# A change to a kernel

A Trainium2 kernel in Tile. Each change is traced through the code before it is run; then its result is given, and at the end why.

## The inputs

From the reference program:

~~~python
D_MODEL = 2048
BATCH = 1
SEQ = 256
DEPTH = 2
N_MIXERS = 2
N_A = (DEPTH + 1) // 2
N_B = DEPTH // 2
S5_WIDTH = D_MODEL
S5_GROUP = 16
S5_GROUPS = S5_WIDTH // S5_GROUP
S5_STATE = 64
S5_DT_MIN = 1e-3
S5_DT_MAX = 1e-1
LRU_WIDTH = ((4 * D_MODEL // 3 + 255) // 256) * 256
LRU_BLOCKS = 16
LRU_BLOCK = LRU_WIDTH // LRU_BLOCKS
LRU_C = 8.0
CONV_WIDTH = 4
FFN_HIDDEN = ((8 * D_MODEL // 3 + 255) // 256) * 256
N_MOD = 6
EPS = 1e-6
kernel_name = "adaln_hybrid_s5_rglru_swiglu"
~~~

The reference program's inputs, by name, type and shape:

~~~text
x: float32 [1, 256, 2048]
c: float32 [1, 2048]
norm_g: float32 [2, 2, 2048]
w_ada: float32 [2, 2048, 12288]
b_ada: float32 [2, 12288]
s5_w_in: float32 [1, 2048, 2048]
s5_lam_re: float32 [1, 128, 64]
s5_lam_im: float32 [1, 128, 64]
s5_log_dt: float32 [1, 128]
s5_b_re: float32 [1, 128, 64, 16]
s5_b_im: float32 [1, 128, 64, 16]
s5_c_re: float32 [1, 128, 16, 64]
s5_c_im: float32 [1, 128, 16, 64]
s5_d: float32 [1, 2048]
s5_w_glu: float32 [1, 2048, 4096]
lru_w_in: float32 [1, 2048, 5632]
lru_conv_w: float32 [1, 4, 1, 2816]
lru_conv_b: float32 [1, 2816]
lru_w_rg: float32 [1, 16, 176, 176]
lru_b_rg: float32 [1, 2816]
lru_w_ig: float32 [1, 16, 176, 176]
lru_b_ig: float32 [1, 2816]
lru_lam: float32 [1, 2816]
lru_w_out: float32 [1, 2816, 2048]
ffn_w_gu: float32 [2, 2048, 11264]
ffn_w_down: float32 [2, 5632, 2048]
final_g: float32 [2048]
~~~

## The kernel

This version passes the check below. Parts that the changes do not touch are left out, as marked.

~~~python
import math
from contextlib import ExitStack
import numpy as np
import concourse.bass as bass
import concourse.tile as tile
from concourse import mybir
from concourse._compat import with_exitstack
from concourse.masks import make_identity
F32 = mybir.dt.float32
F32R = mybir.dt.float32r
I32 = mybir.dt.int32
AF = mybir.ActivationFunctionType
ALU = mybir.AluOpType
ADD, SUB, MUL = ALU.add, ALU.subtract, ALU.mult
PSUM = bass.MemoryType.PSUM
P = 128
T = 256
MAGIC = 12582912.0
LOG2E = 1.4426950408889634
LN2_HI = 0.693359375
LN2_LO = -2.12194440e-4
TWO_PI_A = 6.28125
TWO_PI_B = 0.0019350051879882812
TWO_PI_C = 2.0 * math.pi - TWO_PI_A - TWO_PI_B
PI_LIM = 3.1415925
def bc(ap, axis, n):
    ap = ap.unsqueeze(axis)
    shape = list(ap.shape)
    shape[axis] = n
    return ap.to_broadcast(shape)
# ... lines 31 to 54 left out
class S5:
    def __init__(self, nc, const, gen, ps, lam, bcd, ident):
        self.nc, self.const, self.gen, self.ps = nc, const, gen, ps
        self.lam, self.bcd, self.ident = lam, bcd, ident
        self.work = None
        self.gt = {}
        self.bct = {}
    def load(self):
        self.lam_t = self.const.tile([P, 4, 64], F32, name="s5lam")
        self.nc.sync.dma_start(self.lam_t, self.lam)
    def load_bc(self, t):
        if t < 16:
            bct = self.gen.tile([P, 4, 4, 16], F32, tag="bct", bufs=2, name=f"bct{t}")
            (self.nc.scalar if self.work else self.nc.sync).dma_start(bct, self.bcd[t])
            self.bct[t] = bct
    def prep(self, w):
        nc, c = self.nc, self.const
        v, s = nc.vector, nc.scalar
        N = 64
        lr, li, ldt = (self.lam_t[:, i] for i in range(3))
        self.dsk = self.lam_t[:, 3]
        self.ag = c.tile([P, 2, N, 4], F32, name="s5ag")
        self.al = c.tile([P, 3, N, 5], F32, name="s5al")
        self.dec = c.tile([P, N], F32, name="s5dec")
        self.ph = c.tile([P, 2, 2, N, 8], F32, name="s5ph")
        self.gs = c.tile([P, 2, 4, 4, 32], F32, name="s5gs")
        self.ls = [c.tile([P, 2, 4, 5, 32], F32, name=f"s5ls{i}") for i in range(4)]
        self.d0 = [c.tile([P, 4, 64], F32, name=f"s5d0{i}") for i in range(2)]
        self.T = [c.tile([P, 4, 4, 32], F32, name=f"s5T{i}") for i in range(3)]
        self.id4 = c.tile([P, 32], F32, name="s5id")
# ... lines 85 to 93 left out
        def one(nm):
            return w.tile([P, N], F32, tag=nm, name=nm)
        def two(nm):
            return w.tile([P, 2, N], F32, tag=nm, name=nm)
        mm = w.tile([P, 2, N, 4], F32, name="prm")
        nn = w.tile([P, 2, N, 4], F32, name="prn")
# ... lines 100 to 103 left out
            def wide(x):
                if not k:
                    return bc(x, 1, 2)
                return bc(x, 2, k)
# ... lines 108 to 116 left out
        def normalise(a):
            m = mm[:, :, :, 0]
            v.tensor_tensor(m, a, a, MUL)
            v.tensor_tensor(m[:, 0], m[:, 0], m[:, 1], ADD)
            v.tensor_scalar(m[:, 0], m[:, 0], -0.5, 1.5, MUL, ADD)
            v.tensor_tensor(a, a, bc(m[:, 0], 1, 2), MUL)
# ... lines 123 to 136 left out
        s.activation(hs, r, AF.Sin, scale=0.5)
# ... lines 138 to 201 left out
    def gen_gl(self, t):
# ... lines 203 to 208 left out
        B = [bct[:, i] for i in range(2)]
        C = [bct[:, 2 + i] for i in range(2)]
        m = [g.tile([P, 4, 5, 16], F32, tag=f"gm{i}", bufs=1, name=f"gm{i}_{t}") for i in range(2)]
        def prod(out, a, pw, n):
            e.tensor_tensor(out[:, :, 0:n], bc(a, 2, n), bc(pw, 3, 16), MUL)
# ... lines 214 to 219 left out
        for (x, pr, pi, dst, n, op1, pi2, op2) in (
                (C, alr, ali, self.ls[t % 4], 5, SUB, aln, SUB),
                (B, agr[:, :, 0:3], agi[:, :, 0:3], self.gs, 3, SUB, agi[:, :, 0:3], ADD)):
# ... lines 223 to 228 left out
    def gen_p(self, t):
# ... lines 230 to 233 left out
        pt = g.tile([P, 2, 4, 8, 8], F32, tag="pt", bufs=3, name=f"pt{t}")
# ... lines 235 to 237 left out
        for i in range(2):
            if self.work:
                pm = self.work.tile([P, 2, 4, 8, 8], F32, tag="sm", bufs=1, name=f"pm{i}_{t}")
            else:
                pm = g.tile([P, 2, 4, 128], F32, tag="G", bufs=2, name=f"pm{i}_{t}")
# ... lines 243 to 249 left out
    def gen2(self, t):
# ... lines 251 to 256 left out
        def tr(i):
            if i == 0:
                d["G"] = g.tile([P, 2, 4, 128], F32, tag="G", bufs=2, name=f"G{t}")
            pg = self.ps.tile([P, 4, 128], F32, tag="pg", bufs=1, name=f"pg{t}_{i}")
            for r in range(4):
                nc.tensor.transpose(pg[:, r], gs[:, i, r], self.ident)
            nc.scalar.activation(d["G"][:, i], pg, AF.Copy)
        def tt():
            d["tp"] = pt = self.ps.tile([P, 4, 32], F32, tag="pt", bufs=1, name=f"pt{t}")
            for i in range(2):
                for r in range(4):
                    nc.tensor.matmul(pt[32 * r:32 * r + 32], gs[:, i, r, 3], ls[:, i, r, 0:4], start=(i == 0),
                                     stop=(i == 1), tile_position=(0, 32 * r), skip_group_check=True)
            nc.vector.scalar_tensor_tensor(pt[:, 0], self.id4, self.dsk[:, 4 * t:4 * t + 1], pt[:, 0], MUL, ADD)
        def ev(q):
            for r in range(4):
                nc.scalar.activation(T4[32 * q:32 * q + 32, r, q:4], d["tp"][32 * r:32 * r + 32, 0:4 - q], AF.Copy)
        return [lambda: tr(0), tt, lambda: tr(1), lambda: [ev(q) for q in range(4)]]
    def u2(self, t, u):
        nc = self.nc
        U = self.work.tile([P, 4, 64], F32, tag="U2", bufs=3, name=f"U2_{t}")
        for r in range(4):
            for q in range(4):
                nc.scalar.activation(U[32 * q:32 * q + 32, r], u[32 * r:32 * r + 32, 64 * q:64 * q + 64], AF.Copy)
        self.gt[t]["U"] = U
    def states(self, t):
        if t < 0:
            return [lambda: None] * 5
        nc, w = self.nc, self.work
        v = nc.vector
        d = self.gt[t]
        G, U = d["G"], d["U"]
        st = {}
        def mm(i, rr):
            if i == 0 and rr == 0:
                st["pv"] = self.ps.tile([P, 2, 4, 64], F32, tag="pv", bufs=1, name=f"pv{t}")
            for r in (rr, rr + 1):
                nc.tensor.matmul(st["pv"][:, i, r], G[:, i, r], U[:, r], start=True, stop=True)
        def chain():
            pt = d["pt"].rearrange("p i r a b -> p i (r a b)")
            d0 = d["d0"].rearrange("p r n -> p (r n)")
            vv = st["pv"].rearrange("p i r n -> p i (r n)")
            def wt(nm):
                return w.tile([P, 2, T], F32, tag=nm, bufs=1, name=f"{nm}_{t}")
# ... lines 301 to 307 left out
            S = w.tile([P, 2, 4, 64], F32, tag="S", bufs=2, name=f"S_{t}")
# ... lines 309 to 313 left out
            d["S"] = S
        return [lambda i=i, r=r: mm(i, r) for i in range(2) for r in (0, 2)] + [chain]
    def outs(self, t, done):
        if t < 0:
            return [lambda: None] * 5
        nc = self.nc
        d = self.gt[t]
        ls = self.ls[t % 4]
        st = {}
        def out(r):
            U, S, T4 = d["U"], d["S"], d["T"]
            if r == 0:
                st["py"] = self.ps.tile([P, 4, 64], F32, tag="py", bufs=1, name=f"py{t}")
            py = st["py"]
            nc.tensor.matmul(py[:, r], T4[:, r], U[:, r], start=True, stop=False, skip_group_check=True)
            for j in range(2):
                nc.tensor.matmul(py[:, r, 1:64], ls[:, j, r, 1:5], S[:, j, r, 0:63],
                                 start=False, stop=(j == 1), skip_group_check=True)
        def fin(q):
            for r in range(4):
                done(t, r, q, st["py"][32 * q:32 * q + 32, r])
            if q == 3:
                del self.gt[t]
        return [lambda r=r: out(r) for r in range(4)] + [lambda: [fin(q) for q in range(4)]]
class Stream:
    def __init__(self, nc, raw, spl, items, nraw, npiece, cond, condz, ones, raw_mod):
        self.nc, self.raw, self.spl = nc, raw, spl
        self.items, self.nraw, self.npiece = items, nraw, npiece
        self.cond, self.condz, self.ones, self.mod = cond, condz, ones, raw_mod
        self.loaded = 0
        self.done = 0
        self.tiles = {}
        self.pieces = []
        self.live = 0
        self.part = 0
        self.ps = self.ew = None
        self.bank = None
        self.rows = None
        self.late = False
    def load(self, upto):
        while self.loaded < min(upto, len(self.items)):
            kind, ap, n = self.items[self.loaded]
            t = self.raw.tile([P, 2048], F32, tag="raw", name=f"raw{self.loaded}")
            nk = n if kind == "w" else 16
            self.nc.sync.dma_start(t[:, 0:nk * P], ap)
            self.tiles[self.loaded] = t
            self.loaded += 1
    def step(self):
        nc = self.nc
        i = self.done
        self.load(i + self.nraw)
        kind, _, n = self.items[i]
        t = self.tiles[i]
        if kind != "w":
            getattr(self, "ada_" + kind)(t, n)
            self.done += 1
            return
        h = (n + 1) // 2
        a, b = ((0, h), (h, n))[self.part]
        k = b - a
        wh = self.spl.tile([P, 8, P], F32R, tag="wh", name=f"wh{i}_{a}")
        wl = self.spl.tile([P, 8, P], F32R, tag="wl", name=f"wl{i}_{a}")
        src = t[:, a * P:b * P]
        dh = wh[:, 0:k].rearrange("p k m -> p (k m)")
        nc.scalar.activation(dh, src, AF.Copy)
        nc.vector.tensor_tensor(wl[:, 0:k].rearrange("p k m -> p (k m)"), src, dh.bitcast(F32), SUB)
        for j in range(k):
            self.pieces.append((wh[:, j], wl[:, j], j == k - 1))
        self.live += 1
        self.part += 1
        if self.part == 2:
            self.part = 0
            self.done += 1
    def ada_a(self, t, n):
        self.nc.vector.tensor_tensor_reduce(t, t, self.cond, 1.0, 0.0, MUL, ADD, self.mod[:, n:n + 1])
    def ada_p(self, t, n):
        nc = self.nc
        q = n % 4
        if q == 0:
            self.bank = self.ps.tile([P, 512], F32, tag="pa", bufs=1, name=f"pa{n}")
        for c in range(4):
            nc.tensor.matmul(self.bank[32 * c:32 * c + 32], self.condz[:, 4 * q + c], t[:, 512 * c:512 * c + 512],
                             start=(q == 0), stop=(q == 3), tile_position=(0, 32 * c), skip_group_check=True)
        if q == 1:
            self.rows_out()
        if q == 3:
            rows = self.ew.tile([P, 512], F32, tag="par", bufs=1, name=f"par{n}")
            nc.scalar.activation(rows, self.bank, AF.Copy)
            self.rows = (rows, n)
    ada_q = ada_p
    def cols(self, dst, src):
        if self.late:
            self.nc.vector.tensor_copy(dst, src)
        else:
            self.nc.scalar.activation(dst, src, AF.Copy)
    def rows_out(self):
        if self.rows:
            nc, (rows, n) = self.nc, self.rows
            pc = self.ps.tile([P, 4], F32, tag="pc", bufs=1, name=f"pc{n}")
            for j in range(4):
                nc.tensor.matmul(pc[:, j:j + 1], rows[:, j * P:j * P + P], self.ones[:, 0:1], start=True, stop=True)
            self.cols(self.mod[:, n - 3:n + 1], pc)
            self.rows = None
    def fill(self, n):
        while n and self.done < len(self.items) and self.items[self.done][0] == "q":
            self.step()
            n -= 1
    def upto(self, n):
        while self.done < n:
            self.step()
    def ahead(self, n=1000):
        while n and self.done < len(self.items):
            kind = self.items[self.done][0]
            if kind == "q" or kind == "w" and self.live >= self.npiece:
                return
            self.step()
            n -= 1
    def next(self):
        if not self.pieces:
            self.ahead()
        self.cur = self.pieces.pop(0)
        return self.cur[0], self.cur[1]
    def used(self):
        if self.cur[2]:
            self.live -= 1
            self.ahead()
    def take(self, n):
        while len(self.pieces) < n:
            self.step()
        out, self.pieces = self.pieces[:n], self.pieces[n:]
        return out
    def free(self, n):
        self.live -= n
        self.ahead()
class Model:
    def __init__(self, ctx, tc, d, out):
        self.ctx, self.tc, self.nc, self.d, self.out = ctx, tc, tc.nc, d, out
        self.side = []
    def pump(self, n=1):
        while self.side and n:
            try:
                next(self.side[0])
                n -= 1
            except StopIteration:
                self.side.pop(0)
    def mac(self, bank, w, x, first, last):
        mm = self.nc.tensor.matmul
        wh, wl = w
        if first:
            mm(bank, wh, x, start=True, stop=False, skip_group_check=True)
            mm(bank[:, 0], wl, x[:, 0], start=False, stop=False, skip_group_check=True)
        else:
            mm(bank[:, 0], wl, x[:, 0], start=False, stop=False, skip_group_check=True)
            mm(bank, wh, x, start=False, stop=last, skip_group_check=True)
    def product(self, ps, rhs, nk, name):
        bank = self.bank(ps, name)
        for k in range(nk):
            self.mac(bank, self.st.next(), rhs(k), k == 0, k == nk - 1)
            self.st.used()
        return bank
    def product2(self, banks, rhs, nk=16, n=16, after={}, lead=0):
        w = [[], []]
        for k in range(nk + lead):
            if k < nk and k % n == 0:
                t = self.st.take(2 * n)
                w[0] += t[:n]
                w[1] += t[n:]
            for i, j in ((0, k), (1, k - lead)):
                if 0 <= j < nk:
                    self.mac(banks[i], w[i][j][0:2], rhs(j), j == 0, j == nk - 1)
                    if w[i][j][2]:
                        self.st.free(1)
            for f in after.get(k, ()):
                f()
    def bank(self, ps, name):
        return ps.tile([P, 2, T], F32, tag="mm", name=name)
    def halves(self, pool, bank, dst, name):
        nc = self.nc
        lo = pool.tile([P, T], F32, tag="evlo", bufs=2, name=f"lo_{name}")
        nc.scalar.activation(lo, bank[:, 1], AF.Copy)
        nc.vector.tensor_tensor(dst, bank[:, 0], lo, ADD)
    def split(self, dst, src):
        self.nc.scalar.activation(dst[:, 0], src, AF.Copy)
        self.nc.vector.tensor_tensor(dst[:, 1], src, dst[:, 0].bitcast(F32), SUB)
    def mods(self, layer, which):
        b = layer * 96 + which * 16
        m = self.mod[:, b:b + 16]
        self.nc.vector.tensor_tensor(m, self.modr[:, b:b + 16], self.bada[:, b:b + 16], ADD)
        return m
    def scale(self, layer, which):
        sc = self.mods(layer, 3 * which + 1)
        self.sh = self.mods(layer, 3 * which)
        self.gsc = self.gscs[:, layer, which]
        self.nc.vector.scalar_tensor_tensor(self.gsc, sc, 1.0, self.ng[:, 2 * layer + which], ADD, MUL)
    def sq_add(self, k, e=None):
        nc = self.nc
        e = e or nc.vector
        if k == 0:
            nc.scalar.activation(self.acc, self.X[:, k], AF.Square)
            return
        sq = self.sqp.tile([P, T], F32, tag="sq", bufs=2, name=f"sq{k}")
        nc.scalar.activation(sq, self.X[:, k], AF.Square)
        if k < 15:
            e.tensor_tensor(self.acc, self.acc, sq, ADD)
        self.sq = sq
    def norm_stat(self, ps, name):
        nc = self.nc
        var = self.sqp.tile([P, 2], F32, tag="var", bufs=1, name=f"var_{name}")
        rs = self.sqp.tile([P, 2], F32, tag="rs", bufs=1, name=f"rs_{name}")
        bank = self.bank(ps, f"nrm_{name}")
        for h in range(2):
            nc.tensor.matmul(bank[:, 0, h:h + 1], self.acc[:, h * P:h * P + P], self.ones[:, 0:1],
                             start=(h == 0), stop=False, skip_group_check=True)
        yield
        for h in range(2):
            nc.tensor.matmul(bank[:, 0, h:h + 1], self.sq[:, h * P:h * P + P], self.ones[:, 0:1],
                             start=False, stop=(h == 1), skip_group_check=True)
        nc.vector.tensor_scalar(var, bank[:, 0, 0:2], 1.0 / 2048.0, 1e-6, MUL, ADD)
        nc.gpsimd.tensor_tensor(rs, var, self.mhalf, ALU.pow)
        yield
        bank = self.bank(ps, f"nrb_{name}")
        for h in range(2):
            nc.tensor.matmul(bank[:, 0, h * P:h * P + P], rs[:, h:h + 1].to_broadcast([P, P]), self.ident,
                             start=True, stop=True)
        self.rs = bank[:, 0]
    def norm_apply(self, rs, name):
        nc, st = self.nc, self.st
        ts = {}
        def scaled(k):
            ts[k] = self.ew.tile([P, T], F32, tag="nt1", bufs=4, name=f"nt{name}_{k}")
            nc.scalar.activation(ts[k], self.X[:, k], AF.Copy, scale=self.gsc[:, k:k + 1])
        rsb = self.ew.tile([P, T], F32, tag="rsb", bufs=1, name=f"rsb_{name}")
        for k in (1, 3, 5):
            scaled(k)
        nc.scalar.activation(rsb, rs, AF.Copy)
        def norm(k):
            if k >= 16:
                return
            if k % 2:
                nc.gpsimd.tensor_tensor(ts[k], ts[k], rsb, MUL)
            else:
                ts[k] = self.ew.tile([P, T], F32, tag="nt0", bufs=2, name=f"nt{name}_{k}")
                nc.vector.scalar_tensor_tensor(ts[k], self.X[:, k], self.gsc[:, k:k + 1], rs, MUL, MUL)
            nc.scalar.activation(self.H[:, k, 0], ts[k], AF.Identity, bias=self.sh[:, k:k + 1])
        def low(k):
            nc.vector.scalar_tensor_tensor(self.H[:, k, 1], ts[k], self.sh[:, k:k + 1],
                                           self.H[:, k, 0].bitcast(F32), ADD, SUB)
        norm(0)
        norm(1)
        norm(2)
        scaled(7)
        for k in range(0, 16, 2):
            low(k)
            norm(k + 3)
            norm(k + 4)
            low(k + 1)
            if k + 9 < 16:
                scaled(k + 9)
            if k == 4:
                st.fill(4)
    def modulate(self, ps, name):
        st = self.st
        stat = self.norm_stat(ps, name)
        next(stat)
        st.fill(1)
        next(stat)
        st.fill(1)
        next(stat, None)
        st.fill(1)
        self.norm_apply(self.rs, name)
        banks = [self.bank(ps, f"{name}_first{i}") for i in range(2)]
        self.product2(banks, self.rhs_h)
        st.rows_out()
        return banks
    def rhs_h(self, k):
        return self.H[:, k]
    def ffn(self, layer, perm, nxt):
        nc, tc = self.nc, self.tc
        with ExitStack() as c:
            hp = c.enter_context(tc.tile_pool(name=f"ffn{layer}", bufs=1))
# ... lines 594 to 596 left out
            hid = hp.tile([P, 22, 2, T], F32R, name=f"hid{layer}")
            for half in range(2):
                for j in range(22):
                    nm = f"{layer}_{half}_{j}"
                    if j == 0 and half == 0:
                        bg, bu = first
                    else:
                        bg = self.product(ps, self.rhs_h, 16, f"g{nm}")
                        bu = self.product(ps, self.rhs_h, 16, f"u{nm}")
                    g = hp.tile([P, T], F32, tag="g", bufs=2, name=f"gs{nm}")
                    u = hp.tile([P, T], F32, tag="u", bufs=2, name=f"us{nm}")
                    self.halves(hp, bg, g, f"g{nm}")
                    nc.scalar.activation(g, g, AF.Silu)
                    self.halves(hp, bu, u, f"u{nm}")
                    nc.vector.tensor_tensor(u, g, u, MUL)
                    self.split(hid[:, j], u)
                    self.pump()
                if half == 0:
                    g2 = self.mods(layer, 5)
                elif nxt:
                    self.scale(*nxt)
                for m in range(16):
                    nm = f"{layer}_{half}_{m}"
                    bd = self.product(ps, lambda k: hid[:, k], 22, f"d{nm}")
                    if half == 1 and m:
                        self.sq_add(m - 1)
                    x = self.X[:, m]
                    t = hp.tile([P, T], F32, tag="dt", bufs=2, name=f"dt{nm}")
                    gm = g2[:, m:m + 1]
                    nc.vector.scalar_tensor_tensor(t, bd[:, 1], gm, x, MUL, ADD)
                    if perm and half == 1:
                        nc.vector.scalar_tensor_tensor(
                            x.rearrange("p (m q) -> p q m", q=4), bd[:, 0].rearrange("p (q m) -> p q m", q=4), gm,
                            t.rearrange("p (q m) -> p q m", q=4), MUL, ADD)
                    else:
                        nc.vector.scalar_tensor_tensor(x, bd[:, 0], gm, t, MUL, ADD)
                    self.pump()
                if half == 1:
                    self.sq_add(15)
    def s5_layer(self):
        nc, tc, d = self.nc, self.tc, self.d
        st = self.st
        Y = self.X
        with ExitStack() as c:
            const = c.enter_context(tc.tile_pool(name="s5c", bufs=1))
            gen = c.enter_context(tc.tile_pool(name="s5g", bufs=1))
            s5ps = c.enter_context(tc.tile_pool(name="s5ps", bufs=1, space=PSUM))
            mm = c.enter_context(tc.tile_pool(name="s5mm", bufs=2, space=PSUM))
            s5 = S5(nc, const, gen, s5ps, d["s5lam"], d["s5bc"], self.ident)
            s5.load()
            st.load(NRAW)
            nc.sync.dma_start(self.ng, d["gains"])
            nc.sync.dma_start(self.bada, d["bada"])
# ... lines 650 to 652 left out
            def ready(a, b):
                for m in (0, 16):
                    nc.vector.tensor_tensor(self.mod[:, m + a:m + b], self.modr[:, m + a:m + b],
                                            self.bada[:, m + a:m + b], ADD)
                self.sh, self.gsc = self.mod[:, 0:16], self.gscs[:, 0, 0]
                nc.vector.scalar_tensor_tensor(self.gsc[:, a:b], self.mod[:, 16 + a:16 + b], 1.0,
                                               self.ng[:, 0, a:b], ADD, MUL)
            def low(k):
                nc.vector.tensor_tensor(self.H[:, k, 1], nts[k % 8], self.H[:, k, 0].bitcast(F32), SUB)
            def norm(a, b):
                for k in range(a, b):
                    x, gsc, sh = self.X[:, k], self.gsc[:, k:k + 1], self.sh[:, k:k + 1]
                    nc.scalar.activation(self.H[:, k, 0], x, AF.Identity, bias=sh, scale=gsc)
                    (nc.gpsimd if k % 2 else nc.vector).tensor_scalar(nts[k % 8], x, gsc, sh, MUL, ADD)
                    if k > a:
                        low(k - 1)
                low(b - 1)
            stat = self.norm_stat(mm, "s5")
            with tc.tile_pool(name="s5prep", bufs=1) as pw:
                prep = s5.prep(pw)
                for i in range(18):
                    st.step()
                    if i == 3:
                        nc.sync.dma_start(self.X, d["x"])
                    for _ in range(2):
                        next(prep, None)
                    if i >= 10:
                        self.sq_add(2 * i - 20, nc.gpsimd)
                        self.sq_add(2 * i - 19, nc.gpsimd)
                for _ in prep:
                    pass
            next(stat)
            st.step()
            next(stat)
            s5.gen_gl(0)
            s5.gen_p(0)
            s5.work = c.enter_context(tc.tile_pool(name="s5w", bufs=1))
            nts = [s5.work.tile([P, 2, T], F32, tag=nm, bufs=n, name=f"{nm}{i}_n")
                   for nm, n in (("S", 2), ("sm", 1), ("sn", 1)) for i in range(n)]
            nts = [t[:, i] for t in nts for i in range(2)]
            for i in range(19, 28):
                st.step()
                if i == 21:
                    next(stat, None)
                    for k in range(16):
                        nc.vector.tensor_tensor(self.X[:, k], self.X[:, k], self.rs, MUL)
                if i == 25:
# ... lines 700 to 702 left out
                    s5.gen_gl(1)
            st.late = True
            st.step()
            st.step()
            def into(bank, k):
                wh, wl = st.next()
                h = self.H[:, k]
                nc.tensor.matmul(bank, wh, h[:, 0], start=(k == 0), stop=False)
                nc.tensor.matmul(bank, wh, h[:, 1], start=False, stop=False)
                nc.tensor.matmul(bank, wl, h[:, 0], start=False, stop=(k == 15))
            def in_bank(t):
                return mm.tile([P, 2, T], F32, tag="mm", name=f"in{t}")[:, 0]
# ... lines 715 to 719 left out
            norm(4, 8)
            st.step()
            ready(8, 12)
            norm(8, 12)
            st.step()
            for k in range(7):
                into(bank, k)
                st.used()
            st.step()
            g = s5.gen2(1)
            for k in range(7, 12):
                into(bank, k)
                if k > 7:
                    st.used()
                if k == 8:
                    g[0]()
# ... lines 736 to 741 left out
            st.live -= 1
            st.ahead()
            def gelu(t, r, q, py):
                nc.scalar.activation(Y[32 * r:32 * r + 32, t, 64 * q:64 * q + 64], py, AF.Gelu_apprx_tanh)
            late = []
            cut = [0]
            def upto(n):
                for k in range(cut[0], n):
                    self.split(self.H[:, k], Y[:, k])
                cut[0] = max(n, cut[0])
            for t in range(16):
                o, a, g = s5.outs(t - 2, gelu), s5.states(t - 1), s5.gen2(t + 1) if t else g
                fill = {0: late, 3: a[0:2], 4: a[2:4], 5: a[4:], 6: o[0:1], 7: o[1:2], 8: o[2:3], 9: o[3:4],
                        10: o[4:], 11: g[0:1], 12: g[1:2], 13: g[2:3]}
                if t == 0:
                    fill = {}
                else:
                    bank = in_bank(t)
                if t == 15:
                    fill[8] = fill.pop(5) + fill[8]
                late = g[3:]
                for k in range(0 if t else 12, 16):
                    into(bank, k)
                    if t == 15 and k == 15:
                        s5.u2(t, bank)
                    st.used()
                    if t == 15 and 3 < k < 11:
                        upto(k - 3)
                    for f in fill.get(k, ()):
# ... lines 771 to 778 left out
            def rhs(k):
                if k < 14:
                    upto(14)
                return self.H[:, k]
            out14, st15, out15 = s5.outs(14, gelu), s5.states(15), s5.outs(15, gelu)
            after = {3: st15, 5: out14 + [lambda: upto(15)], 13: out15 + [lambda: upto(16), st.rows_out]}
            banks = [mm.tile([P, 2, T], F32, tag="mm", name=f"glu{i}") for i in range(2)]
            self.product2(banks, rhs, after=after, lead=4)
            g1 = self.mods(0, 2)
            v, g = self.acc, s5.work.tile([P, 2, T], F32, tag="sm", bufs=1, name="gg0")
            lo = s5.work.tile([P, 2, T], F32, tag="sn", bufs=1, name="lo0")
            for i, o in enumerate((v, g[:, 0])):
                nc.scalar.activation(lo[:, i], banks[i][:, 1], AF.Copy)
                nc.vector.tensor_tensor(o, banks[i][:, 0], lo[:, i], ADD)
            nc.scalar.activation(g[:, 0], g[:, 0], AF.Sigmoid)
            nc.vector.scalar_tensor_tensor(v, v, g1[:, 0:1], g[:, 0], MUL, MUL)
    def glu(self):
        nc, ps, d, g1 = self.nc, self.ps, self.d, self.mod[:, 32:48]
        with self.tc.tile_pool(name="glu", bufs=1) as wk:
            nc.scalar.dma_start(self.X, d["x"])
            V, G = {}, {}
            def gate(m):
                if m:
                    nc.scalar.activation(G[m], G[m], AF.Sigmoid)
            def add(m):
                if m:
                    nc.vector.scalar_tensor_tensor(V[m], V[m], g1[:, m:m + 1], G.pop(m), MUL, MUL)
                nc.vector.tensor_tensor(self.X[:, m], self.X[:, m], V.pop(m), ADD)
            V[0] = self.acc
            for m in range(1, 16):
                bv = self.product(ps, self.rhs_h, 16, f"v{m}")
                if m > 1:
                    self.sq_add(m - 2)
                gate(m - 1)
                V[m] = wk.tile([P, T], F32, tag="v", bufs=2, name=f"vv{m}")
                self.halves(wk, bv, V[m], f"v{m}")
                bg = self.product(ps, self.rhs_h, 16, f"gt{m}")
                if m == 15:
                    self.scale(0, 1)
                add(m - 1)
                G[m] = wk.tile([P, T], F32, tag="g", bufs=2, name=f"gg{m}")
                self.halves(wk, bg, G[m], f"gt{m}")
            gate(15)
            self.sq_add(14)
            add(15)
            self.sq_add(15)
    def lru_prep(self, const, pw):
        nc, d, v = self.nc, self.d, self.nc.vector
        self.prm = prm = const.tile([P, 8, 22], F32, name="lrup")
        nc.sync.dma_start(prm, d["lruv"])
        self.nh = const.tile([P, 2, 22], F32, name="lrunh")
        self.hb = const.tile([P, 2, 22], F32, name="lruhb")
        yield
        v.tensor_scalar(self.hb, prm[:, 5:7], 0.5, None, MUL)
        lam = prm[:, 7]
        z, w, q, sm, a = (pw.tile([P, 22], F32, name=f"lp{i}") for i in range(5))
        v.tensor_scalar(z, lam, -1.0, None, MUL)
        v.tensor_tensor(a, lam, z, ALU.min)
        yield from exp_ops(nc, [pw.tile([P, 22], F32, name=f"lex{i}") for i in range(7)], w, a)
        v.tensor_scalar(q, w, 2.0, None, ADD)
        v.reciprocal(q, q)
        v.tensor_tensor(w, w, q, MUL)
        v.tensor_tensor(q, w, w, MUL)
        yield
        v.tensor_scalar(sm, q, 1.0 / 17, None, MUL)
        for i in range(15, 1, -2):
            v.scalar_tensor_tensor(sm, sm, 1.0 / i, q, ADD, MUL)
        yield
        v.tensor_scalar(sm, sm, 1.0, 2.0, ADD, MUL)
        v.tensor_tensor(sm, sm, w, MUL)
        v.scalar_tensor_tensor(sm, z, 0.0, sm, ALU.max, ADD)
        v.tensor_scalar(self.nh[:, 0], sm, -2.0, None, MUL)
        v.tensor_scalar(self.nh[:, 1], sm, -4.0, None, MUL)
    def lru_layer(self):
        nc, tc, d = self.nc, self.tc, self.d
        v, s, e = nc.vector, nc.scalar, nc.gpsimd
        with ExitStack() as c:
            big = c.enter_context(tc.tile_pool(name="lrub", bufs=1))
            ps = self.ps
            prm = self.prm
            xb = big.tile([P, 22, T], F32, name="xb")
            xr = [big.tile([P, T + 4], F32, name=f"xr{i}") for i in range(2)]
            for i in range(2):
                v.memset(xr[i][:, 0:4], 0.0)
            with tc.tile_pool(name="lrun", bufs=1) as nw:
                self.ew = nw
                first = self.modulate(ps, "lru")
            rps = c.enter_context(tc.tile_pool(name="lrurps", bufs=2, space=PSUM))
            wk = c.enter_context(tc.tile_pool(name="lruw", bufs=1))
            offs = [0]
            for j in range(22):
                offs.append(offs[-1] + len(lru_ks(j)))
            wri = {}
            def load_ri(j):
                if j < 22:
                    n = offs[j + 1] - offs[j]
                    wri[j] = wk.tile([P, 4, 2, P], F32, tag="wri", bufs=2, name=f"wri{j}")
                    nc.sync.dma_start(wri[j][:, 0:n], d["lruri"][:, offs[j]:offs[j + 1]])
            load_ri(0)
            load_ri(1)
            R = [dict() for _ in range(22)]
            G = [dict() for _ in range(22)]
            def wt(nm, j, bufs):
                return wk.tile([P, T], F32, tag=nm, bufs=bufs, name=f"{nm}{j}")
            def r0(j):
                ks = lru_ks(j)
                w = wri.pop(j)
                R[j]["ps"] = rps.tile([P, 2, T], F32, tag="ri", bufs=2, name=f"ri{j}")
                for i in range(2):
                    for a, k in enumerate(ks):
                        nc.tensor.matmul(R[j]["ps"][:, i], w[:, a, i], xb[:, k],
                                         start=(a == 0), stop=(a == len(ks) - 1))
                load_ri(j + 2)
            def r1(j):
                r = R[j]
                for nm in ("tr", "ti", "tau", "ex"):
                    r[nm] = wt(nm, j, 4 if nm != "tr" else 2)
                for i, nm in enumerate(("tr", "ti")):
                    s.activation(r[nm], r["ps"][:, i], AF.Tanh, bias=self.hb[:, i, j:j + 1], scale=0.5)
                for i, (nm, f) in enumerate((("tau", AF.Tanh), ("ex", AF.Exp))):
                    n = self.nh[:, i, j:j + 1]
                    s.activation(r[nm], r["tr"], f, bias=n, scale=n)
            def r2(j):
                r = R[j]
                r["a"] = wt("av", j, 4)
                tau, ex, a = r["tau"], r["ex"], r["a"]
                v.tensor_scalar(ex, ex, 0.5, 0.5, MUL, ADD)
                v.scalar_tensor_tensor(r["ti"], r["ti"], 1.0, xb[:, j], ADD, MUL)
                v.scalar_tensor_tensor(a, tau, -1.0, ex, ADD, MUL)
                v.scalar_tensor_tensor(ex, a, 2.0, ex, ADD, MUL)
                v.scalar_tensor_tensor(a, tau, 1.0, ex, ADD, MUL)
            def r3(j):
                if j % 2 == 0:
                    return
                for i in (j - 1, j):
                    s.activation(R[i]["tau"], R[i]["tau"], AF.Sqrt, scale=-1.0)
                for i in (j - 1, j):
                    r = R[i]
                    e.tensor_tensor(r["ti"], r["ti"], r["ex"], MUL)
                    e.tensor_tensor(r["tau"], r["tau"], r["ti"], MUL)
            def r4(j):
                if j % 2 == 0:
                    return
                for i in (j - 1, j):
                    v.tensor_tensor_scan(xb[:, i], R[i]["a"], R[i]["tau"], 0.0, MUL, ADD)
                    R[i].clear()
            def g0(j):
                G[j]["ps"] = self.product(ps, self.rhs_h, 16, f"lg{j}")
            def g1(j):
                G[j]["g"] = wt("gl", j, 3)
                self.halves(wk, G[j]["ps"], G[j]["g"], f"lg{j}")
            def g2(j):
                s.activation(G[j]["g"], G[j]["g"], AF.Gelu_apprx_tanh)
            def g3(j):
                v.tensor_tensor(xb[:, j], G[j]["g"], xb[:, j], MUL)
                G[j].clear()
                if j < 6:
                    self.split(dst[j], xb[:, j])
            ext = big.tile([P, 6, 2, T], F32R, name="yext")
            dst = [ext[:, k] for k in range(6)] + [self.H[:, k] for k in range(16)]
            def x0(j):
                if j < 2:
                    bank = first[j]
                else:
                    bank = self.product(ps, self.rhs_h, 16, f"xb{j}")
                x = xr[j % 2]
                self.halves(wk, bank, x[:, 4:], f"xb{j}")
                s.activation(xb[:, j], x[:, 4:], AF.Identity, bias=prm[:, 4, j:j + 1], scale=prm[:, 3, j:j + 1])
                for q in range(2, -1, -1):
                    v.scalar_tensor_tensor(xb[:, j], x[:, 1 + q:1 + q + T], prm[:, q, j:j + 1], xb[:, j], MUL, ADD)
            steps = ((x0, 0), (g0, 22), (r0, 4), (r4, 7), (r3, 6), (r2, 5), (r1, 4), (g3, 24), (g2, 23), (g1, 22))
            for it in range(46):
                for f, lag in steps:
# ... lines 952 to 954 left out
            def y(k):
                while ys[0] < min(k + 6, 22):
                    self.split(dst[ys[0]], xb[:, ys[0]])
                    ys[0] += 1
                return dst[k]
            wo = [self.bank(ps, f"wo{i}") for i in range(2)]
            self.product2(wo, y, 22, 11)
            g1v = self.mods(1, 2)
            for m in range(16):
                if m == 14:
                    self.scale(1, 1)
                bd = wo[m] if m < 2 else self.product(ps, lambda k: dst[k], 22, f"wo{m}")
                if m:
                    self.sq_add(m - 1)
                x = self.X[:, m]
                t = wk.tile([P, T], F32, tag="dt", bufs=2, name=f"dto{m}")
                gm = g1v[:, m:m + 1]
                v.scalar_tensor_tensor(t, bd[:, 1], gm, x, MUL, ADD)
                v.scalar_tensor_tensor(x, bd[:, 0], gm, t, MUL, ADD)
            self.sq_add(15)
    def run(self):
        nc, tc, ctx, d = self.nc, self.tc, self.ctx, self.d
        const = ctx.enter_context(tc.tile_pool(name="const", bufs=1))
        main = ctx.enter_context(tc.tile_pool(name="main", bufs=1))
        raw = ctx.enter_context(tc.tile_pool(name="raw", bufs=NRAW))
        spl = ctx.enter_context(tc.tile_pool(name="spl", bufs=NPIECE))
        self.ident = const.tile([P, P], F32, name="ident")
        make_identity(nc, self.ident)
        self.ones = const.tile([P, P], F32, name="ones")
        nc.vector.memset(self.ones, 1.0)
        self.mhalf = const.tile([P, 2], F32, name="mhalf")
        nc.vector.memset(self.mhalf, -0.5)
        condz = const.tile([P, 16, 32], F32, name="condz")
        nc.vector.memset(condz, 0.0)
        condt = const.tile([P, 16], F32, name="condt")
        nc.sync.dma_start(condt, d["ct"])
        nc.scalar.activation(condz[:, :, 0], condt, AF.Silu)
        self.bada = const.tile([P, 192], F32, name="bada")
        self.ng = const.tile([P, 5, 16], F32, name="ng")
        self.modr = const.tile([P, 192], F32, name="modr")
        self.mod = const.tile([P, 192], F32, name="mod")
        self.gscs = const.tile([P, 2, 2, 16], F32, name="gscs")
        self.acc = const.tile([P, T], F32, name="acc")
        self.sqp = const
        cond = main.tile([P, 2048], F32, name="cond")
        self.X = main.tile([P, 16, T], F32, name="X")
        self.H = main.tile([P, 16, 2, T], F32R, name="H")
        def ada(a, b):
            return [(KINDS[n], d["wada"][n], n) for n in range(a, b)]
        def mix(w, a, num, den=1, lead=0):
            o, a = [], list(a)
            acc = 0
            for i, x in enumerate(w):
                o.append(x)
                acc += num if i >= lead else 0
                while a and acc >= den:
                    o.append(a.pop(0))
                    acc -= den
            return o + a
        win = [("w", d["s5win"][m], 16) for m in range(16)]
        wglu = [("w", d["s5glu"][m], 16) for m in range(32)]
        gu = [[[("w", d[f"gu{l}"][h, m], 16) for m in range(44)] for h in range(2)] for l in range(2)]
        dn = [[[("w", d[f"dn{l}"][h, m], 11) for m in range(32)] for h in range(2)] for l in range(2)]
        lin = [("w", d["lruin"][m], 16) for m in range(44)]
        lout = [("w", d["lruout"][m], 11) for m in [0, 2, 1, 3] + list(range(4, 32))]
        early = ada(32, 60)
        ps, rest = ([x for x in early if x[0] == k] for k in "pa")
        pairs = [x for ab in zip(ps[4:], rest) for x in ab]
        items = [x for i in range(0, 16, 4) for x in ada(i, i + 4) + win[:i // 12] + ada(i + 16, i + 20)]
        items += win[1:3] + mix(win[3:], ps[0:4] + pairs, 28, 13)
        items += mix(wglu, ada(60, 80), 2, 3, 2) + gu[0][0][:2] + ada(80, 84) + mix(gu[0][0][2:], ada(84, 96), 1, 2)
        items += mix(dn[0][0], ada(96, 108), 3, 8) + mix(gu[0][1], ada(108, 134), 12, 20)
        items += mix(dn[0][1], ada(134, 140) + ada(144, 150), 3, 8)
        items += lin[:2] + ada(140, 144) + lin[2:22]
        items += mix(lin[22:], ada(150, 164), 2, 3) + mix(lout, ada(164, 176), 1, 2, 4)
        items += gu[1][0][:2] + ada(176, 180) + mix(gu[1][0][2:], ada(180, 192), 1, 2)
        items += dn[1][0] + gu[1][1] + dn[1][1]
        assert sorted(x[2] for x in items if x[0] != "w") == list(range(192))
        self.st = Stream(nc, raw, spl, items, NRAW, NPIECE, cond, condz, self.ones, self.modr)
        self.cond = cond
        self.st.ps = ctx.enter_context(tc.tile_pool(name="side", bufs=1, space=PSUM))
        self.st.ew = const
        self.s5_layer()
        self.ps = ctx.enter_context(tc.tile_pool(name="mm", bufs=4, space=PSUM))
        self.glu()
        with ExitStack() as c:
            lp = c.enter_context(tc.tile_pool(name="lrup", bufs=1))
            self.side.append(self.lru_prep(lp, lp))
            self.ffn(0, True, (1, 0))
            self.lru_layer()
        self.ffn(1, False, None)
        for _ in self.norm_stat(self.ps, "fin"):
            pass
# ... lines 1048 to 1051 left out
NRAW = 4
NPIECE = 4
KINDS = "p" * 32 + "ppppaaaappppaaaappppaaaapppp" + "a" * 20 + "q" * 4 + "a" * 56 + "q" * 4 + "a" * 32 + "q" * 4 + "a" * 12
def lru_ks(j):
    b0, b1 = (128 * j) // 176, (128 * j + 127) // 176
    return list(range((176 * b0) // 128, (176 * (b1 + 1) - 1) // 128 + 1))
@with_exitstack
def trunk(ctx, tc, d, out):
    with tc.manual_schedule():
        Model(ctx, tc, d, out).run()
def lay_out(i):
    def blocks(w, nk):
        K, M = w.shape
        return w.reshape(K // (P * nk), nk, P, M // P, P).transpose(3, 0, 2, 1, 4).reshape(-1, P, nk * P)
    def pair(w, nk):
        b = blocks(w, nk)
        h = b.shape[0] // 2
        return np.stack([b[:h], b[h:]], 1).reshape(b.shape)
    def cols(a):
        a = a.reshape(a.shape[:-1] + (a.shape[-1] // P, P))
        return np.moveaxis(a, -1, 0)
# ... lines 1073 to 1084 left out
    o["bada"] = cols(i["b_ada"]).reshape(P, 192)
    o["gains"] = cols(np.concatenate([i["norm_g"].reshape(4, 2048), i["final_g"][None]], 0))
    o["s5win"] = blocks(i["s5_w_in"][0], 16)
    o["s5glu"] = pair(i["s5_w_glu"][0], 16)
    def states(a):
        return a.reshape(64, 2, 64).transpose(1, 2, 0).reshape(P, 64)
    ldt = np.broadcast_to(i["s5_log_dt"][0][:, None], (P, 64))
    dsk = np.repeat(i["s5_d"][0].reshape(16, P).T, 4, axis=1)
    o["s5lam"] = np.stack([states(i["s5_lam_re"][0]), states(i["s5_lam_im"][0]), states(ldt), dsk], 1)
    def group(a):
        return a.reshape(16, 4, 2, 64, 16).transpose(0, 2, 3, 1, 4).reshape(16, P, 4, 16)
# ... lines 1096 to 1117 left out
def kernel(**inputs):
# ... lines 1119 to 1122 left out
    for name, a in lay_out({k: np.asarray(v) for k, v in inputs.items()}).items():
        arrays[f"in_{name}"] = a
        d[name] = nc.dram_tensor(f"in_{name}", a.shape, mybir.dt.from_np(a.dtype), kind="ExternalInput").ap()
    out = nc.dram_tensor("out_0_dram", (16, P, T), F32, kind="ExternalOutput").ap()
# ... lines 1127 to 1132 left out
~~~

## The check

Each version is built for the chip and then run in the instruction-level simulator with its race detector on. The run must end, and the outputs must be finite and agree with the reference within bounds. A version can fail by a data race, a semaphore race, a deadlock, NaN or inf, wrong values, a read of memory that it has not written, or a refusal by the build. The simulator fills memory that was never written with NaN and refuses most reads of bytes that still belong to an earlier tile. Tile gives a tile its slot at its first write; tiles of one tag take their slots in the order in which the code first writes them, while other ready work may be reordered; a deadlock over slots is found when the kernel is built. The race detector takes semaphore waits and drains, with what follows from them, as order. Queue order serves between TensorE's matmuls and transposes, except in the row-tile case below; on another engine it does not order a compute instruction's write after an earlier compute instruction's read, whatever the distance. It also counts as data races, when nothing orders them, two engines on one PSUM bank and 32-partition quadrant, reads included; two matmuls from different row tiles of one tiling mode into one bank and quadrant; and two Pool instructions in which different Q7 cores both read or both write the same 16 partitions, the cores being counted from each operand's start partition. A wait on an engine's compute instruction covers its earlier compute instructions. Most reads of SBUF or PSUM bytes last written under another tensor's name are refused, padding included.

## Change 1, to the kernel above

~~~diff
--- before.py
+++ after.py
@@ -433,10 +433,11 @@
             self.ahead()
         self.cur = self.pieces.pop(0)
         return self.cur[0], self.cur[1]
-    def used(self):
+    def used(self, wait=False):
         if self.cur[2]:
             self.live -= 1
-            self.ahead()
+            if not wait:
+                self.ahead()
     def take(self, n):
         while len(self.pieces) < n:
             self.step()
@@ -465,11 +466,11 @@
         else:
             mm(bank[:, 0], wl, x[:, 0], start=False, stop=False, skip_group_check=True)
             mm(bank, wh, x, start=False, stop=last, skip_group_check=True)
-    def product(self, ps, rhs, nk, name):
+    def product(self, ps, rhs, nk, name, last=False):
         bank = self.bank(ps, name)
         for k in range(nk):
             self.mac(bank, self.st.next(), rhs(k), k == 0, k == nk - 1)
-            self.st.used()
+            self.st.used(last and k == nk - 1)
         return bank
     def product2(self, banks, rhs, nk=16, n=16, after={}, lead=0):
         w = [[], []]
@@ -569,8 +570,9 @@
             low(k + 1)
             if k + 9 < 16:
                 scaled(k + 9)
-            if k == 4:
+            if k == 2:
                 st.fill(4)
+                st.ahead()
     def modulate(self, ps, name):
         st = self.st
         stat = self.norm_stat(ps, name)
@@ -617,7 +619,7 @@
                     self.scale(*nxt)
                 for m in range(16):
                     nm = f"{layer}_{half}_{m}"
-                    bd = self.product(ps, lambda k: hid[:, k], 22, f"d{nm}")
+                    bd = self.product(ps, lambda k: hid[:, k], 22, f"d{nm}", half == 1 and m == 15)
                     if half == 1 and m:
                         self.sq_add(m - 1)
                     x = self.X[:, m]
@@ -802,10 +804,10 @@
                     nc.scalar.activation(G[m], G[m], AF.Sigmoid)
             def add(m):
                 if m:
-                    nc.vector.scalar_tensor_tensor(V[m], V[m], g1[:, m:m + 1], G.pop(m), MUL, MUL)
+                    nc.vector.scalar_tensor_tensor(V[m], V[m], g1[:, m:m + 1], G[m], MUL, MUL)
                 nc.vector.tensor_tensor(self.X[:, m], self.X[:, m], V.pop(m), ADD)
             V[0] = self.acc
-            for m in range(1, 16):
+            for m in range(1, 15):
                 bv = self.product(ps, self.rhs_h, 16, f"v{m}")
                 if m > 1:
                     self.sq_add(m - 2)
@@ -813,14 +815,24 @@
                 V[m] = wk.tile([P, T], F32, tag="v", bufs=2, name=f"vv{m}")
                 self.halves(wk, bv, V[m], f"v{m}")
                 bg = self.product(ps, self.rhs_h, 16, f"gt{m}")
-                if m == 15:
-                    self.scale(0, 1)
                 add(m - 1)
                 G[m] = wk.tile([P, T], F32, tag="g", bufs=2, name=f"gg{m}")
                 self.halves(wk, bg, G[m], f"gt{m}")
-            gate(15)
+            bg = self.product(ps, self.rhs_h, 16, "gt15")
+            self.sq_add(13)
+            gate(14)
+            G = wk.tile([P, T], F32, tag="g", bufs=2, name="gg15")
+            self.halves(wk, bg, G, "gt15")
+            add(14)
+            bv = self.product(ps, self.rhs_h, 16, "v15", True)
+            self.scale(0, 1)
+            nc.scalar.activation(G, G, AF.Sigmoid)
             self.sq_add(14)
-            add(15)
+            nc.vector.tensor_scalar(G, G, g1[:, 15:16], None, MUL)
+            v = wk.tile([P, T], F32, tag="v", bufs=2, name="vv15")
+            self.halves(wk, bv, v, "v15")
+            nc.vector.tensor_tensor(v, v, G, MUL)
+            nc.vector.tensor_tensor(self.X[:, 15], self.X[:, 15], v, ADD)
             self.sq_add(15)
     def lru_prep(self, const, pw):
         nc, d, v = self.nc, self.d, self.nc.vector
@@ -963,7 +975,7 @@
             for m in range(16):
                 if m == 14:
                     self.scale(1, 1)
-                bd = wo[m] if m < 2 else self.product(ps, lambda k: dst[k], 22, f"wo{m}")
+                bd = wo[m] if m < 2 else self.product(ps, lambda k: dst[k], 22, f"wo{m}", m == 15)
                 if m:
                     self.sq_add(m - 1)
                 x = self.X[:, m]
@@ -1012,7 +1024,7 @@
                     acc -= den
             return o + a
         win = [("w", d["s5win"][m], 16) for m in range(16)]
-        wglu = [("w", d["s5glu"][m], 16) for m in range(32)]
+        wglu = [("w", d["s5glu"][m], 16) for m in [*range(30), 31, 30]]
         gu = [[[("w", d[f"gu{l}"][h, m], 16) for m in range(44)] for h in range(2)] for l in range(2)]
         dn = [[[("w", d[f"dn{l}"][h, m], 11) for m in range(32)] for h in range(2)] for l in range(2)]
         lin = [("w", d["lruin"][m], 16) for m in range(44)]
~~~

### Trace

1. The diff, hunk by hunk.
- `used(self, wait=False)`: the retired half still lowers `live`, but `ahead()` is skipped when `wait` is true. Tags `wh`, `wl` and the stream position are touched.
- `product(..., last=False)`: passes `last and k == nk - 1` to `used`.
- `norm_apply`: `fill(4)` moves from k == 4 to k == 2 and `st.ahead()` is added after it.
- `ffn`: the last down product (half 1, m 15) sets `last`.
- `glu`: `G.pop(m)` becomes `G[m]`. The loop stops at m = 14, and m = 15 is written out with the gate product first and the value product last with `last=True`. Tags `v`, `g`, `evlo`, and bank tag `mm` are touched.
- `lru_layer`: the last output product sets `last`.
- `wglu`: the last two weight items are swapped to 31, 30.

2. Weight order against products. In `glu`, m = 1..14 use two items each, 28 in all, after the two that `product2` took in `s5_layer`. That leaves items 30 and 31 of the list, which are now blocks 31 and 30. `pair` stacks value at even and gate at odd places, so `gt15` reads block 31 and `v15` reads block 30. Gate goes with gate, value with value, and this closes.

3. Arithmetic and tiles of the written-out tail. `add(14)` reads `V[14]` and `G[m]` through the closure. The rebinding `G = wk.tile(...)` comes before `add(14)` is called, so what does `G[m]` mean inside `add`?
- `G` is a local of `glu` that the nested functions `gate` and `add` close over, so they see the value at the time of the call.
- `gate(14)` is called while `G` is still the dict. Then `G = wk.tile([P, T], F32, tag="g", bufs=2, name="gg15")` runs, then `self.halves(wk, bg, G, "gt15")`, then `add(14)`.
- At `add(14)` the expression `G[m]` is therefore the tile `gg15` indexed with 14. It is not the dict entry for gate 14.
- On a `[P, T]` tile, index 14 selects partition 14, by the same indexing that makes `self.X[:, k]` drop a dimension. The operand would be a [256] or [1, 256] row beside `V[14]` of [128, 256].
- The old `G.pop(m)` would have raised on a tile. The change to `G[m]` removes that error and leaves a mismatched operand.

4. Consequence of step 3. The call is `scalar_tensor_tensor(V[14], V[14], g1[:, 14:15], G[14], MUL, MUL)`. Its first input has 128 partitions and its second is one row of `gg15`. A VectorE instruction takes one partition count for all its tensor operands, and the SBUF page of the Trainium skill says that an operand's partitions come from dim 0 of its access pattern. A shape check by the builder would refuse this. If no check refuses it, row 14's values, or whatever follows it, would multiply V[14]. Gate 14 itself is lost in either case, and column block 14 of X would be wrong.

5. Stream position at the end of `glu`, assuming building gets that far.
- `step` turns each weight item into two halves, and `ahead` keeps `live` at 4.
- At the start of `v15` the live halves are v15a, v15b, gu0a and gu0b. The ada items mixed into `wglu` end after its last entry: 30 × 2 / 3 = 20 of them, the full ada(60, 80).
- At k = 7, `used` lowers `live` to 3 and `ahead` steps gu1a. Now `part` is 1 and `done` still points at gu1, kind "w".
- At k = 15, `used(True)` lowers `live` to 3 and does not step gu1b.

6. Does `fill` still reach the four "q" items?
- The items are `gu[0][0][:2] + ada(80, 84)`, so the q items lie behind gu1.
- `fill` runs only `while ... self.items[self.done][0] == "q"`. The kind at `done` is "w", so the three `fill(1)` calls in `modulate` and `fill(4)` at k == 2 all do nothing.
- `st.ahead()` then steps gu1b, which makes `live` 4 and moves `done` to the first q. It returns there through `if kind == "q"`.

7. What follows in `product2`.
- `take(32)` finds 4 halves of 8 pieces, exactly 32, and takes no step.
- Each `free(1)` calls `ahead`, which returns at the q again. `rows_out()` finds `self.rows` None.
- `pieces` is now empty and `done` is still at q item 80.

8. The next product in `ffn`, at j = 1, calls `st.next()`. There `if not self.pieces: self.ahead()` returns at once at the q, and `self.pieces.pop(0)` on an empty list raises. In the previous version the last `used` stepped gu1b, so `done` was already at q when the fills ran.
- The printed lines of `norm_apply` match the diff's line numbers, so nothing is missing there.
- Three lines of `ffn` (594 to 596) are left out. They must at least set `ps` and `first`, and are not guessed at further.

9. The same count at the LRU layer, which shows its code. `dn` items have 11 blocks, giving halves of 6 and 5. The last product retires its fourth half with `wait`, leaving lin0a, lin0b and lin1a live with `part` 1. `lin[:2] + ada(140, 144)` puts the q items behind lin1. The fills again do nothing, `product2` empties the pieces, and `x0(2)` would call `product` and pop from an empty list. This path does not depend on unseen lines.

10. Remaining places.
- Tags `v` and `g` have 2 slots each. `vv15` follows `vv13` and `vv14`, and `vv13` is finished by `add(13)`. `gg15` takes `gg13`'s slot, also finished there.
- The `tensor_scalar` with `g1[:, 15:16]` and the following `tensor_tensor` operate on SBUF fp32 tiles of 128 partitions and are legal.
- `scale(0, 1)` writes `gsc` and `sh` before `norm_apply` reads them.
- `sq_add(13)`, `sq_add(14)` and `sq_add(15)` follow the additions into X[13], X[14] and X[15].
- No new DMA or cross-engine sharing outside Tile's tracking appears.

11. Weighing. Two faults lie on the construction path and neither depends on a schedule. The first met is `add(14)` with `G` rebound to a tile, a mismatched operand on VectorE. If that were let through, building would still stop at the empty `pieces` list, in `ffn` or at the latest in the LRU layer. Wrong values from gate 14 could appear only if both were passed, and the second cannot be. The forecast is that the kernel does not get through the build.

Verdict before the run: the build refuses it (chance of passing: 3 in 100).

### Result

The version was refused by the build.

~~~text
AssertionError: scalar_tensor_tensor partition size mismatch: AP[0] has 128 partitions, AP[2] has 256 partitions
  line 1073, in trunk: Model(ctx, tc, d, out).run()
  line 1051, in run: self.glu()
  line 826, in glu: add(14)
  line 807, in add: nc.vector.scalar_tensor_tensor(V[m], V[m], g1[:, m:m + 1], G[m], MUL, MUL)
~~~

## Trying a fix

Step 3 found it: AP[2], with 256 partitions, is `G[14]` on the rebound `gg15`; AP[0], with 128, is `V[14]`. The tail tile needs its own name. Steps 5 to 9 found the hidden stream stop, which needs `st.ahead()` before `st.fill(4)`; this keeps the delayed split.

~~~diff
--- before.py
+++ after.py
@@ -572,6 +572,6 @@
                 scaled(k + 9)
             if k == 2:
+                st.ahead()
                 st.fill(4)
-                st.ahead()
     def modulate(self, ps, name):
         st = self.st
@@ -822,15 +822,15 @@
             self.sq_add(13)
             gate(14)
-            G = wk.tile([P, T], F32, tag="g", bufs=2, name="gg15")
-            self.halves(wk, bg, G, "gt15")
+            gl = wk.tile([P, T], F32, tag="g", bufs=2, name="gg15")
+            self.halves(wk, bg, gl, "gt15")
             add(14)
             bv = self.product(ps, self.rhs_h, 16, "v15", True)
             self.scale(0, 1)
-            nc.scalar.activation(G, G, AF.Sigmoid)
+            nc.scalar.activation(gl, gl, AF.Sigmoid)
             self.sq_add(14)
-            nc.vector.tensor_scalar(G, G, g1[:, 15:16], None, MUL)
+            nc.vector.tensor_scalar(gl, gl, g1[:, 15:16], None, MUL)
             v = wk.tile([P, T], F32, tag="v", bufs=2, name="vv15")
             self.halves(wk, bv, v, "v15")
-            nc.vector.tensor_tensor(v, v, G, MUL)
+            nc.vector.tensor_tensor(v, v, gl, MUL)
             nc.vector.tensor_tensor(self.X[:, 15], self.X[:, 15], v, ADD)
             self.sq_add(15)
~~~

`G` stays the dict, so `add(14)` reads gate 14. At k == 2, `ahead` steps the withheld half, giving 4 halves and 32 pieces, and `fill(4)` then passes all four q items. `product2` can refill the stream through `free`. No tile or slot is added. The q matmuls and their evacuation now fall together inside the normalisation; their raw loads wait on earlier work, so a deadlock looks unlikely. Chance of passing: 90 in 100.

The patched version passed the check.

The run confirms that the patched version builds and passes the simulator's check; it was not run on a chip. The patch cures the fault, adds no order for the rename and undoes no part of the change beyond the order of `st.fill(4)` and `st.ahead()`. That swap was not tested alone, so its need is not proven. The three `st.fill(1)` calls in `modulate` still find an item of kind "w" and do nothing.

## Why change 1 failed

The deciding rule is the one the message states: the operands of one `scalar_tensor_tensor` must agree in partition count. That `G` means the tile when `add(14)` is called follows from the code alone.

In the kernel before the change, `G` stays a dict through all of `glu`, so `G.pop(m)` returns the stored gate.

With the new tile under its own name, `gl`, the gate stored by the loop is multiplied again, and no check is avoided.

On a chip. The build refuses this version, so no program exists and nothing reaches a chip.

The trace in hindsight. Step 3 decided it, and step 4 drew the refusal from it. The last sentence of step 9 is false: its path does depend on unseen lines, since the loop body that must call `x0` stands in the left-out lines 952 to 954.

The result settles two doubts: step 3's "[256] or [1, 256]", since the message counts 256 partitions, and step 4's "If no check refuses it", since a check does.

The empty piece list of steps 5 to 9 recounts correctly, but no run showed it: the first build stopped earlier, and the patched version already calls `st.ahead()` before `st.fill(4)`. The `ffn` part leaned on left-out lines, as step 8 says.

To carry over. When a change adds an assignment in a function with nested helpers, as this one did when it wrote out the last trip of a loop, check whether the assignment rebinds a name that a helper looks up. If it does, check that the name holds what the helper needs at each later call.
